# Two-layer trunk: gated recurrence, attention and convolved feed-forward blocks

A Trainium2 kernel in Tile, and a series of changes to it. Each change is traced through the code, then its result is given.

The kernel runs a recurrent mixer over 8 heads and a windowed attention mixer, each followed by a gated feed-forward block with a short convolution, on 1024 tokens of width 1024. The projections and feed-forward products split each fp32 operand into a high and a low fp32r part and issue three TensorE matmuls into PSUM; the feed-forward products use seven block products in the manner of Strassen. VectorE and ScalarE evacuate banks and, with GpSimd, do elementwise work, while DMAs stage weights and spill `gd`, `bsd`, `ynd` and `h2d` to DRAM tiles. Generators spawned on `Order` interleave the slower chains with the matmul stream as the code is traced. The framework derives semaphores from recorded tile accesses, and `tc.manual_schedule` blocks fix the order on the engines they list.

## The inputs

The reference program's inputs, by name, type and shape:

~~~text
x: float32 [1, 1024, 1024]
hgrn_w_in: float32 [1, 1024, 4096]
hgrn_lb_logits: float32 [2, 1024]
hgrn_gnorm_w: float32 [1, 128]
hgrn_w_out: float32 [1, 1024, 1024]
swa_w_q: float32 [1, 1024, 1024]
swa_sinks: float32 [1, 16]
swa_w_out: float32 [1, 1024, 1024]
shared_w_kv: float32 [1024, 512]
rel_bias: float32 [32, 16]
ffn_w_in: float32 [2, 1024, 5632]
ffn_conv_w: float32 [2, 3, 5632]
ffn_conv_b: float32 [2, 5632]
ffn_w_out: float32 [2, 2816, 1024]
ln_mix_g: float32 [2, 1024]
ln_mix_b: float32 [2, 1024]
ln_ffn_g: float32 [2, 1024]
ln_ffn_b: float32 [2, 1024]
~~~

## The kernel

This version passes the check below. Parts that the changes do not touch are left out, as marked.

~~~python
from contextlib import ExitStack, nullcontext
import numpy as np
import concourse.bass as bass
import concourse.tile as tile
from concourse import mybir
from concourse._compat import with_exitstack
from concourse.masks import make_identity
F32 = mybir.dt.float32
F32R = mybir.dt.float32r
U8 = mybir.dt.uint8
AF = mybir.ActivationFunctionType
ALU = mybir.AluOpType
P = 128
S = 1024
D = 1024
NB = S // P
KC = D // P
BL = 32
NH = 8
FF = 2816
NF = FF // P
ALPHA = float(4.0 ** 0.25)
LN_EPS = 1e-5
RMS_EPS = 1e-6
NEG = -3.0e38
BUCKETS = (list(range(16)) + [16] * 3 + [17] * 2 + [18] * 3 + [19] * 3 + [20] * 4 + [21] * 4
# ... lines 27 to 44 left out
    def __init__(self):
        self.t = 0.0
        self.chains = []
# ... lines 48 to 58 left out
    def tick(self):
        for task in sorted(self.chains, key=lambda k: k[0]):
            if task[0] <= self.t:
                self.step(task)
    def finish(self, tasks):
        for task in tasks:
            while task[1] is not None:
                self.step(task)
@with_exitstack
def trunk(ctx: ExitStack, tc: tile.TileContext, a: dict, out: bass.AP):
    nc = tc.nc
    PS = bass.MemoryType.PSUM
    od = Order()
    EN = mybir.EngineType
    cp = ctx.enter_context(tc.tile_pool(name="cp", bufs=1))
    sm = ctx.enter_context(tc.tile_pool(name="sm", bufs=2))
    rp = ctx.enter_context(tc.tile_pool(name="rp", bufs=1))
    mmp = ctx.enter_context(tc.tile_pool(name="mmp", bufs=4, space=PS))
    axp = ctx.enter_context(tc.tile_pool(name="axp", bufs=2, space=PS))
    drp = ctx.enter_context(tc.tile_pool(name="drp", bufs=1, space=bass.MemoryType.DRAM))
    cp.tile([P, 224], F32, name="pad0")
    T = cp.tile([P, 2, KC, S], F32R, name="T")
    HL = cp.tile([P, 12 * 1024], F32R, name="HL")
    ident = cp.tile([P, P], F32, name="ident")
    nhalf = cp.tile([P, 1], F32, name="nhalf")
    par = cp.tile([P, 81], F32, name="par")
    cwt = cp.tile([P, 2, 4, 2 * NF], F32, name="cwt")
    lbt = cp.tile([P, 2, NH], F32, name="lbt")
    msk = cp.tile([P, 7 * BL + P], U8, name="msk")
    cp.tile([P, 120], F32, name="pad1")
    h2d = drp.tile([P, 8, D], F32, name="h2d")
    ynd = drp.tile([P, 8, D], F32, name="ynd")
    gd = drp.tile([P, NF, S], F32, name="gd")
    rbd = drp.tile([16, 2 * P], F32, name="rbd")
    lmd = drp.tile([2, 2, D], F32, name="lmd")
    bsd = [drp.tile([P, FF // 256, 2, D], F32, name=f"bsd{l}") for l in range(2)]
    def psmm():
        return mmp.tile([P, 512], F32, name="psmm")
    def psax():
        return axp.tile([P, 1024], F32, name="psax")
    def urgent():
        return tc.high_priority(offset=300)
    ring = {"hl": 4, "raw": 0}
    tail = {}
    raw_tiles = [rp.tile([P, 1024], F32, name=f"raw{i}") for i in range(3)]
    def hl_at(i):
        return HL[:, 2048 * i:2048 * (i + 1)].rearrange("p (h n) -> p h n", h=2)
    def hl_slot(j):
        return hl_at(j // 2)[:, j % 2, :]
    def load(loads):
        raw = raw_tiles[ring["raw"] % 3]
        ring["raw"] += 1
        for view, src in loads(raw):
            nc.sync.dma_start(view, src)
        return raw
    def low_part(lo, src, hi, eng):
        make = lambda e: e.tensor_tensor(lo, src, hi.bitcast(F32), op=ALU.subtract)
        if isinstance(eng, list):
# ... lines 117 to 123 left out
    def split_raw(raw, eng=None):
        ring["hl"] += 1
        return split_into(hl_at((ring["hl"] - 1) % 6), raw, eng)
    def unit(loads, eng=None):
        return split_raw(load(loads), eng)
    def col_unit(w, c0, eng=None):
        wv = w.rearrange("(kc p) c -> p kc c", p=P)
        hl = unit(lambda r: [(r.rearrange("p (k c) -> p k c", k=KC), wv[:, :, c0:c0 + P])], eng)
        return hl.rearrange("p h (k c) -> p h k c", k=KC)
    def mm3(ps, st, mv, start, stop, n=512, group=True):
        free = dict(skip_group_check=not group)
        nc.tensor.matmul(ps, st(0), mv(0), start=start, stop=False, **free)
        nc.tensor.matmul(ps, st(0), mv(1), start=False, stop=False, **free)
        nc.tensor.matmul(ps, st(1), mv(0), start=False, stop=stop, **free)
        od.t += 3 * n / 2365.0
    def mm32(ps, lhsT, rhs, start=True, stop=True, cost=0.218, **kw):
        nc.tensor.matmul(ps, lhsT, rhs, start=start, stop=stop, **kw)
        od.t += cost
    def tr(ps, src):
        nc.tensor.transpose(ps, src, ident)
        od.t += 0.109
    def proj_T(hl, half, ps):
        for kc in range(KC):
            mm3(ps, lambda i: hl[:, i, kc, :], lambda i: T[:, i, kc, half * 512:(half + 1) * 512],
                kc == 0, kc == KC - 1)
            od.tick()
    def proj_tok(us, tp, ps):
        for i in range(2):
            for kc in range(KC):
                mm3(ps[:, i * 256:(i + 1) * 256], lambda j: T[:, j, kc, (2 * tp + i) * P:(2 * tp + i + 1) * P],
                    lambda j: us[kc // 4][:, j, kc % 4, :], kc == 0, kc == KC - 1, n=256)
                od.tick()
    def split(hi, lo, src, eng=None):
        nc.scalar.copy(hi, src)
        return low_part(lo, src, hi, eng)
    def split_scaled(hi, lo, src, scale):
        nc.scalar.activation(hi, src, AF.Copy, scale=scale)
        nc.vector.scalar_tensor_tensor(lo, src, scale, hi.bitcast(F32), op0=ALU.mult, op1=ALU.subtract)
    half_stats = {}
    def ln_half(tb, i):
        if tb not in half_stats:
            half_stats[tb] = sm.tile([P, 2, 6], F32, name="st", bufs=8)
        nc.vector.bn_stats(half_stats[tb][:, i, :], Y[:, tb, i * 512:(i + 1) * 512])
    def ln_stats(tb):
        st = half_stats.pop(tb)
        mv = sm.tile([P, 2], F32, name="mv")
        rs = sm.tile([P, 1], F32, name="rs")
# ... lines 171 to 181 left out
    def ln_by_rows(tb, rows, dst, n=1):
        y = Y[:, tb, :]
        mv, rs = ln_stats(tb)
        parts = [slice(h * D // n, (h + 1) * D // n) for h in range(n)]
        for hs in parts:
            nc.vector.scalar_tensor_tensor(y[:, hs], y[:, hs], mv[:, 0:1], rows[0][:, hs],
                                           op0=ALU.subtract, op1=ALU.mult)
        for hs in parts:
            made = nc.vector.scalar_tensor_tensor(y[:, hs], y[:, hs], rs, rows[1][:, hs], op0=ALU.mult, op1=ALU.add)
            nc.sync.dma_start(dst[:, hs], y[:, hs])
        return made
# ... lines 193 to 196 left out
    def Y_to_T(h0, h1, t0, t1, eng=None):
        ts = slice(t0 * P, t1 * P)
        split(T[:, 0, h0:h1, ts], T[:, 1, h0:h1, ts], Y[:, h0:h1, ts], eng)
# ... lines 200 to 205 left out
    def late_load(rows, u):
        return load(out_loads(rows, 1, (2 * u, 2 * u + 1)))
# ... lines 208 to 210 left out
    def out_late(us, raw, u, TX):
# ... lines 212 to 214 left out
        for b in range(2):
            us.append(place[:, b * 1024:(b + 1) * 1024].rearrange("p (h n) -> p h n", h=2))
    def out_part(ps, us, tb, kcs, first=0, last=KC - 1):
        for kc in kcs:
            mm3(ps, lambda j: T[:, j, kc, tb * P:(tb + 1) * P], lambda j: us[kc][:, j, :], kc == first, kc == last)
            od.tick()
    def out_proj(us, begun, raws, rows, resid, ff, ln):
        tasks, late = [], []
        for tb in range(NB):
            nc.sync.dma_start(Y[:, tb, :], resid(tb))
        ff.row_loads()
        for tb, ps in enumerate(begun):
            out_part(ps, us, tb, [KC - 1])
        for dh in range(2):
            if dh:
                ff.weights(1)
            for tb in range(NB):
                if dh == 0 and tb < 4:
                    out_late(late, raws[tb], tb, ff.TX)
                    if tb == 0:
                        raws.append(late_load(rows, 3))
                elif dh == 0 and tb == 4:
                    ff.weights(0)
                if dh:
                    tb = (tb + 4) % NB
                if dh == 0 and tb < len(begun):
                    ps = begun[tb]
                else:
                    ps = psmm()
                    out_part(ps, late if dh else us, tb, range(KC))
                y = Y[:, tb, dh * 512:(dh + 1) * 512]
                with urgent() if dh else nullcontext():
                    nc.vector.scalar_tensor_tensor(y, y, ALPHA, ps, op0=ALU.mult, op1=ALU.add)
                    ln_half(tb, dh)
                if dh == 1:
                    tasks.append(od.spawn(ln(tb)))
                    od.tick()
        return tasks
# ... lines 253 to 257 left out
    class Up:
        def __init__(self, l, pool, rx):
            self.l, self.rx = l, rx
            self.wv = a["ffn_w_in"][l].rearrange("(kc p) c -> p kc c", p=P)
            first = pool.tile([P, 2, 2, 4, 512], F32R, name="TX")
            self.pair = first
            self.TX = [first[:, 0], first[:, 1], pool.tile([P, 2, 4, 512], F32R, name="TZ")]
# ... lines 265 to 308 left out
        def weight_load(self, fc):
            whole = lambda j: (hl_slot(j) if j < 12 else tail["R"][:, j - 12, :])
            ws = [whole((0 if fc % 2 else 8) + i) for i in range(7)]
            if fc == 2:
                ws[6] = whole(7)
            self.W[fc] = ws
            blocks = lambda i, h: ws[2 * i + h].rearrange("p (b n) -> p b n", b=2)
            r1, r2 = [], []
            for r in (r1, r2):
                j = self.pieces % 4 if fc > 1 else (1, 0, 2, 1)[self.pieces]
                self.pieces += 1
                r.append(Y[:, 7, :] if j == 3 else self.rx[j])
            r1, r2 = [r[0].rearrange("p (b n) -> p b n", b=2) for r in (r1, r2)]
            b11, b21, b12, b22 = r1[:, 0], r1[:, 1], r2[:, 0], r2[:, 1]
            for dst, r, c in ((b11, 0, 0), (b21, 1, 0), (b12, 0, 1), (b22, 1, 1)):
                c0 = (fc + c * NF) * P
                nc.sync.dma_start(dst.rearrange("p (k c) -> p k c", k=4), self.wv[:, 4 * r:4 * r + 4, c0:c0 + P])
            self.raw[fc] = blocks, r1, r2
# ... lines 327 to 338 left out
        def weight_steps(self, fc):
            blocks, r1, r2 = self.raw.pop(fc)
            b11, b21, b12, b22 = r1[:, 0], r1[:, 1], r2[:, 0], r2[:, 1]
            ws = self.W[fc]
            split(blocks(0, 0), blocks(0, 1), r1)
            split(ws[6][:, :512], ws[6][:, 512:], b22)
            tt(b11, b12, b11, op=sub)
            tt(b12, b22, b12, op=sub)
            tt(b22, b22, b11, op=sub)
            tt(b21, b21, b22, op=sub)
            yield
            split(blocks(1, 0), blocks(1, 1), r1, self.lows)
            yield
            split(blocks(2, 0), blocks(2, 1), r2, self.lows if fc else None)
        def down_load(self):
            if not self.sums:
                return
            i, q = divmod(self.sums[0], 2)
            self.own = Y[:, 6, :].rearrange("p (k b n) -> p k b n", k=2, b=2)
            for k in range(2):
                row = (k * (FF // 256) + i) * P
                nc.sync.dma_start(self.own[:, k], self.quarter(a["ffn_w_out"][self.l][row:row + P, :], q))
        def quarter(self, rows, q):
            return rows.rearrange("p (b q n) -> p b q n", b=2, q=2)[:, :, q, :]
        def down_sums(self):
            if not self.sums:
                return
            i, q = divmod(self.sums.pop(0), 2)
            (b11, b12), (b21, b22) = [(self.own[:, k, 0], self.own[:, k, 1]) for k in range(2)]
            for x, y, z in ((b11, b12, b11), (b12, b22, b12), (b22, b22, b11), (b21, b21, b22)):
                tt(x, y, z, op=sub)
            for k in range(2):
                nc.sync.dma_start(self.quarter(bsd[self.l][:, i, k, :], q), self.own[:, k])
        def product(self, p, fc, ps, first=True, group=True):
            TX = self.TX
            moving = {1: lambda j, k: T[:, j, k, :512], 2: lambda j, k: T[:, j, 4 + k, :512],
                      3: lambda j, k: TX[1][:, j, k, :], 4: lambda j, k: T[:, j, 4 + k, 512:],
                      5: lambda j, k: T[:, j, k, 512:], 6: lambda j, k: TX[0][:, j, k, :],
                      7: lambda j, k: TX[2][:, j, k, :]}[p]
            block = {1: 0, 2: 1, 5: 2, 4: 3, 7: 4, 6: 5, 3: 6}[p]
            ws = self.W[fc]
            fixed = lambda j, k: (ws[6][:, 512 * j + 128 * k:512 * j + 128 * k + 128] if block == 6 else
                                  ws[block // 2 * 2 + j][:, 512 * (block % 2) + 128 * k:512 * (block % 2) + 128 * k + 128])
            for k in range(4):
                mm3(ps, lambda j: fixed(j, k), lambda j: moving(j, k), first and k == 0, k == 3, group=group)
                od.tick()
            return ps
        def chained(self, p, fc, banks):
            A, B, M = [banks.get(i) for i in (1, 2, 5)]
            C = Y[:, 2 * (fc % 2):2 * (fc % 2) + 2, :]
            C11, C21, C12, C22 = C[:, 0, :512], C[:, 0, 512:], C[:, 1, :512], C[:, 1, 512:]
            self.product(p, fc, {2: B, 5: M, 3: M}.get(p, A), first=p in (1, 2, 5), group=p == 2)
            ahead, lows = self.ahead, self.lows
            if p == 3:
                tt(C12, C12, M, op=add)
                self.second = self.convolve(3, fc, C)
                if fc + 2 < NF:
                    self.ahead = ahead = self.weight_steps(fc + 2)
                    next(ahead)
                if fc + 3 < NF:
                    self.weight_load(fc + 3)
                self.down_load()
            elif p == 6:
                nc.scalar.copy(C12, A)
                next(self.second)
                next(ahead, None)
                next(self.second)
            elif p == 7:
                nc.scalar.copy(C22, A)
                tt(C22, C22, M, op=add)
                next(ahead, None)
                while lows:
                    lows.pop(0)()
                if fc in (6, 9, 12, 15):
                    self.down_sums()
                    self.down_load()
            elif p == 2:
                tt(C11, C11, B, op=add)
                next(self.second, None)
            elif p == 4:
                nc.scalar.copy(C21, A)
                self.silu = self.convolve(4, fc, C)
                next(self.silu)
                self.down_sums()
                if fc == NF - 1:
                    next(self.silu)
                    next(self.silu, None)
            elif p == 1:
                nc.scalar.copy(C11, A)
                next(self.silu)
                next(self.silu, None)
        def begun(self, p, fc, ps, banks):
            C = Y[:, 2 * (fc % 2):2 * (fc % 2) + 2, :]
            C11, C21, C12, C22 = C[:, 0, :512], C[:, 0, 512:], C[:, 1, :512], C[:, 1, 512:]
            if p in (1, 6, 7, 4):
                with urgent():
                    nc.scalar.copy({1: C11, 6: C12, 7: C22, 4: C21}[p], ps)
            if p in (2, 3):
                tt(C11 if p == 2 else C12, C11 if p == 2 else C12, ps, op=add)
# ... lines 438 to 443 left out
        def collect(self, p, fc, ps):
            C = Y[:, 2 * (fc % 2):2 * (fc % 2) + 2, :]
# ... lines 446 to 461 left out
        def convolve(self, p, fc, C):
            l, part = self.l, 0 if p == 4 else 1
            ci = fc + part * NF
            u, ca = C[:, part, :], Y[:, 4 + fc % 2, :]
            c = (C[:, 0, :] if fc > 1 else Y[:, 6, :]) if part else ca
            nc.scalar.activation(c, u, AF.Identity, bias=cwt[:, l, 3, ci:ci + 1], scale=cwt[:, l, 2, ci:ci + 1])
            yield
            for sh in (1, 2):
                nc.vector.scalar_tensor_tensor(c[:, sh:], u[:, :S - sh], cwt[:, l, 2 - sh, ci:ci + 1],
                                               c[:, sh:], op0=ALU.mult, op1=ALU.add)
            yield
            if part == 0:
                nc.scalar.activation(c, c, AF.Silu)
            else:
                tt(ca, ca, c, op=ALU.mult)
                nc.sync.dma_start(gd[:, fc, :], ca)
        def run(self, ready, down):
            od.finish(ready[:4])
            tiles = [psax(), psax()]
            ax = [tiles[i % 2][:, i // 2 * 512:(i // 2 + 1) * 512] for i in range(4)]
            for (p, fc), ps in zip([(p, fc) for p in (4, 5) for fc in range(2)], ax):
                self.product(p, fc, ps, group=p == 4)
            for tb in range(4):
                while tb not in self.turned:
                    od.step(ready[4 + tb])
            with tc.issue_after(self.made.ins), tc.issue_after(self.cast.ins):
                od.finish(ready[4:])
            self.last()
            mm = [psmm() for _ in range(4)]
            self.pairs = [mm, ax]
            for (p, fc), ps in zip([(p, fc) for p in (1, 2) for fc in range(2)], mm):
                self.collect(p, fc, self.product(p, fc, ps, group=p == 2))
            for p in (6, 7):
                for fc in range(2):
                    self.collect(p, fc, self.product(p, fc, mm[fc], first=False, group=False))
                    if p == 7:
                        self.collect(4, fc, ax[fc])
                        self.collect(5, fc, ax[2 + fc])
            self.weights(2)
            banks, n = mm[2:] + ax[:2] + mm[:2] + ax[2:], 0
            held = {}
            todo = [(1, 2), (3, 0), (3, 1)]
            todo += [(p, 2) for p in (2, 6, 5, 7)] + [(1, 3), (4, 2), (3, 2)]
            for fc in range(3, NF):
                todo += [(p, fc) for p in (6, 5, 7, 2, 4)] + [(1, fc + 1)] * (fc < NF - 1) + [(3, fc)]
            for p, fc in todo:
                if p == 1 and fc == 3:
                    self.weights(3)
                    self.weight_load(4)
                    self.weight_load(5)
                if p in (1, 2, 5) and fc > 1:
                    held.setdefault(fc, {})[p] = banks[n % 8]
                    n += 1
                if fc < 2:
                    self.collect(p, fc, self.product(p, fc, ax[2 + fc], first=False, group=False))
                elif fc == 2 or fc == 3 and p == 1:
                    own = held[fc].get({6: 1, 7: 1, 4: 1, 3: 5}.get(p, p))
                    self.product(p, fc, own, first=p in (1, 2, 5), group=p == 2)
                    self.begun(p, fc, own, held[fc])
                    if p == 3:
                        self.second = iter([0, 0])
                        self.ahead = self.weight_steps(4)
                        next(self.ahead)
                        self.down_load()
                else:
                    with tc.manual_schedule(engines={EN.PE, EN.Activation, EN.DVE}):
                        self.chained(p, fc, held[fc])
                if fc == NF - 1 and p in (5, 2, 4):
                    down.ahead.append(down.operands(0, len(down.ahead)))
            for _ in self.second:
                pass
    class Down:
        H = NF // 2
        ORDER = [1, 2, 5, 6, 7, 3, 4]
        def __init__(self, l, raw):
            self.last = l == 1
            self.w, self.sums, self.tasks, self.ahead = a["ffn_w_out"][l], bsd[l], [], []
            self.raw = list(raw)
        def begin(self, pool, banks):
            self.banks = banks
            self.R = pool.tile([P, 2, self.H, 512], F32, name="R")
            n = len(self.ahead) % 3
            self.raw = self.raw[:3 - n] + [pool.tile([P, 1024], F32, name="rd")] + self.raw[3 - n:]
        def block_a(self, dst, k, ar, ac):
            nc.sync.dma_start(dst, gd[:, ac * self.H + k, ar * 512:(ar + 1) * 512])
        def block_b(self, dst, k, br, bc):
            f0 = (br * self.H + k) * P
            nc.sync.dma_start(dst, self.w[f0:f0 + P, bc * 512:(bc + 1) * 512])
        def sum_b(self, dst, k, t):
            i, j = {1: (0, 0), 3: (0, 1), 4: (1, 0), 2: (1, 1)}[t]
            nc.sync.dma_start(dst, self.sums[:, k, i, j * 512:(j + 1) * 512])
        def operands(self, i, k):
            p = self.ORDER[i]
            R = self.R[:, :, k, :] if i > 1 else None
            x = self.raw[0].rearrange("p (b n) -> p b n", b=2)
            self.raw = self.raw[1:] + self.raw[:1]
            if p == 1:
                self.block_a(x[:, 0], k, 0, 0)
                self.block_b(x[:, 1], k, 0, 0)
            elif p == 2:
                self.block_a(x[:, 0], k, 0, 1)
                self.block_b(x[:, 1], k, 1, 0)
            elif p == 5:
                self.block_a(R[:, 0], k, 1, 0)
                self.block_a(x[:, 0], k, 1, 1)
                self.sum_b(R[:, 1], k, 1)
                tt(R[:, 0], R[:, 0], x[:, 0], op=add)
                x = R
            elif p == 6:
                self.block_a(x[:, 0], k, 0, 0)
                self.sum_b(R[:, 1], k, 2)
                tt(R[:, 0], R[:, 0], x[:, 0], op=sub)
                x = R
            elif p == 7:
                self.block_a(x[:, 0], k, 1, 1)
                self.sum_b(x[:, 1], k, 3)
                tt(x[:, 0], x[:, 0], R[:, 0], op=sub)
            elif p == 3:
                self.block_a(x[:, 0], k, 0, 1)
                self.block_b(x[:, 1], k, 1, 1)
                tt(x[:, 0], x[:, 0], R[:, 0], op=sub)
            else:
                self.block_a(x[:, 0], k, 1, 1)
                self.sum_b(x[:, 1], k, 4)
            slots = {3: [10, 11, 12, 13, 14, 2, 7, 8, 9, 0, 1], 4: [6, 3, 4, 5, 2, 0, 1, 6, 3, 4, 5]}
            j = slots[p][k] if p in slots and not self.last else (i * self.H + k) % 15
            j = (j + 4) % 7 if j < 7 else j
            if j < 6:
                hl = hl_at(j)
            elif j == 6:
                hl = tail["R"][:, :2, :]
            else:
                hl = T[:, (j - 7) // 4, (j - 7) % 4 * 2:(j - 7) % 4 * 2 + 2, :]
            hl = hl.rearrange("p h (b n) -> p h b n", b=2)
            split(hl[:, 0], hl[:, 1], x)
            return hl
        def evacuate(self, p, tb, ps, ln):
            lo, hi = [Y[:, t, :].rearrange("p (h n) -> p h n", h=2) for t in (tb, tb + 4)]
            both = ps.unsqueeze(1).to_broadcast([P, 2, 512])
            if p == 1:
                for y in (lo, hi):
                    nc.vector.scalar_tensor_tensor(y, y, ALPHA, both, op0=ALU.mult, op1=ALU.add)
            elif p in (6, 7):
                tt(hi, hi, both, op=add)
            for y in {2: [lo[:, 0]], 5: [lo[:, 1], hi[:, 1]], 6: [lo[:, 1]], 3: [lo[:, 1]], 4: [hi[:, 0]]}.get(p, []):
                tt(y, y, ps, op=add)
            if p in (2, 3, 4, 7):
                ln_half(tb if p in (2, 3) else tb + 4, 0 if p in (2, 4) else 1)
            if p in (3, 4):
                task = ln(tb if p == 3 else tb + 4, self)
                if task is not None:
                    self.tasks.append(od.spawn(task))
        def product(self, i, ln):
            p, H = self.ORDER[i], self.H
            banks = self.banks[i % 2]
            hls, late = dict(enumerate(self.ahead)) if i == 0 else {}, H - (4 if p == 4 or self.last and p == 3 else 5)
            if self.last and p == 4:
                late = 0
            held = []
            steps = [(k, tb) for k in range(late) for tb in range(4)]
            for k, tb in steps + [(k, tb) for tb in range(4) for k in range(late, H)]:
                if k not in hls:
                    hls[k] = self.operands(i, k)
                hl = hls[k]
                mm3(banks[tb], lambda j: hl[:, j, 0, tb * P:(tb + 1) * P], lambda j: hl[:, j, 1, :],
                    k == 0, k == H - 1)
                od.tick()
                if k == H - 1:
                    if i < 2:
                        self.later.append(lambda p=p, tb=tb: self.evacuate(p, tb, banks[tb], ln))
                    elif i == 3 or self.last and p == 3:
                        held.append(tb)
                        if tb > 1:
                            self.evacuate(p, held.pop(0), banks[tb - 2], ln)
                    else:
                        self.evacuate(p, tb, banks[tb], ln)
                yield
            for tb in held:
                self.evacuate(p, tb, banks[tb], ln)
        def run(self, end_rows, ln):
            self.later = [lambda tb=tb: nc.sync.dma_start(Y[:, tb, :], ynd[:, tb, :]) for tb in (0, 4, 1, 5, 2, 6, 3, 7)]
            for i in range(7):
                for n, _ in enumerate(self.product(i, ln)):
                    if n % 4 == 3 and 44 * i + n > 8 and self.later:
                        self.later.pop(0)()
                    if i == 5 and n == 20:
                        row_tiles([self.free_rows(j) for j in range(2)], *end_rows)
            return self.tasks
        def free_rows(self, j):
            return self.R[:, 0, 2 * j:2 * j + 2, :].rearrange("p a n -> p (a n)")
    x = a["x"][0]
    w_in = a["hgrn_w_in"][0]
    w_iv = w_in.rearrange("(kc p) c -> p kc c", p=P)
    hod = drp.tile([P, 6, S], F32, name="hod")
    ctx.enter_context(tc.tile_pool(name="rpad", bufs=1, side="right")).tile([P, 8], F32, name="rpad")
    with tc.tile_pool(name="hp", bufs=1, reuse_waits="tile") as hp:
        def v_load(h, u):
            return load(lambda r: [(r.rearrange("p (k c) -> p k c", k=4),
                                    w_iv[:, 4 * u:4 * u + 4, 2 * D + h * P:2 * D + (h + 2) * P])])
# ... lines 661 to 663 left out
        VT, GT = {}, {}
        state = {"first": -1, "turned": -1, "summed": -1, "wide": -1, "done": -1, "values": 1, "projected": -1}
        def v_block(us, tp):
            if tp == 0:
                VT[0] = hp.tile([P, 2, NB, P], F32, name="V")
# ... lines 669 to 674 left out
        one = hp.tile([P, P], F32, name="one")
        nc.gpsimd.memset(one, 1.0)
        A = hp.tile([P, NB, P], F32, name="A")
        nc.gpsimd.memset(A, 0.0)
        Ab = hp.tile([P, NB, BL], F32, name="Ab")
        nc.gpsimd.memset(Ab, 0.0)
        xpool = ExitStack()
        X = xpool.enter_context(tc.tile_pool(name="xp", bufs=1, side="right", reuse_waits="tile")).tile(
            [P, NB, D], F32, name="X")
        XF = {tb: hp.tile([P, S], F32, name=n) for tb, n in enumerate(("kp", "og", "gt1", "gt2", "qp", "tot", "St", "kd"))}
        with tc.tile_pool(name="ep", bufs=1, reuse_waits="tile") as ep:
            pr = ep.tile([81, P], F32, name="pr")
            turned_x = {}
            def x_load(tb):
                nc.sync.dma_start(X[:, tb, :], x[tb * P:(tb + 1) * P, :])
# ... lines 690 to 706 left out
            def x_copy(tb):
                nc.vector.tensor_copy(XF[tb], copies[tb])
# ... lines 709 to 716 left out
            warm = sm.tile([P, 1], F32, name="warm")
            mf = hp.tile([P, 7 * BL + P], F32, name="fg")
# ... lines 719 to 763 left out
            lm = ep.tile([P, NH], F32, name="lm")
            le = ep.tile([P, 2, NH], F32, name="le")
# ... lines 766 to 780 left out
        def conv_params():
            yield 290.0
            crs = []
            for l in range(2):
                for k in range(2):
                    cr = hp.tile([88, P], F32, name="cr", bufs=4)
# ... lines 787 to 791 left out
            rb = hp.tile([32, 16], F32, name="rb")
            nc.sync.dma_start(rb, a["rel_bias"])
            oh = hp.tile([32, 2 * P], F32, name="oh")
# ... lines 795 to 801 left out
            rl = hp.tile([16, 2 * P], F32, name="oh")
# ... lines 803 to 807 left out
        SX = {}
        for p in (3, 6):
            SX[p] = pools[p].enter_context(tc.tile_pool(name=f"sx{p}", bufs=1, side="right", reuse_waits="tile")).tile(
# ... lines 811 to 825 left out
        N = len(pairs)
# ... lines 827 to 843 left out
        def two(t):
            return t.rearrange("p (b n) -> p b n", b=2)
# ... lines 846 to 854 left out
        def load_second(n):
            half_load(pieces[n][1], columns(n)[1])
# ... lines 857 to 864 left out
        def first_split(n):
            split_two(n, 1, 2, pieces[n][0])
# ... lines 867 to 874 left out
        def third_split(n):
            split_two(n, 7, 6, pieces[n][2])
        def second_split(n):
            split_two(n, 5, 4, pieces[n][0])
        def last_split(n):
            split_one(n, 3, pieces[n][1][:, 1])
# ... lines 881 to 886 left out
        def job(key, *fs):
            jobs.setdefault(key, []).extend(fs)
# ... lines 889 to 910 left out
        def product(n, p):
            kind, h = pairs[n]
            if p == 1:
                bank[n] = {1: psmm()}
                if kind == "fq":
                    assert state["first"] >= h - 1
                    dest[n] = hp.tile([P, S], F32, name="fg"), hp.tile([P, S], F32, name="qs")
                elif kind == "g":
                    dest[n] = [hp.tile([P, S], F32, name=f"gt{(h + i) % 3}") for i in range(2)]
                    GT[h], GT[h + 1] = dest[n]
                else:
                    VT[h // 2] = hp.tile([P, 2, NB, P], F32, name="V")
# ... lines 923 to 936 left out
            M = bank[n].get(5)
            with urgent():
# ... lines 939 to 951 left out
                elif p == 2:
                    tt(D0[:, H0], D0[:, H0], ps, op=add)
                    if kind == "fq":
                        while state["turned"] < h - 1:
                            od.step(chain)
                        state["kp"] = hp.tile([P, S], F32, name="kp")
# ... lines 958 to 987 left out
        def recur(h, qs, fg, kp):
            SP = {0: (7.5, 4.4, 4.4, 2.8, 2.8, 3.2, 8.0), NH - 1: (7.0, 4.2, 4.2, 2.4, 2.6, 2.6, 8.0)}.get(
                h, (7.0, 5.0, 5.0, 2.8, 2.8, 3.2, 8.0))
            qp = hp.tile([P, S], F32, name="qp")
            tot = hp.tile([P, S], F32, name="tot")
            def column_sums(ps, r, n):
                rv = r.rearrange("p (c b t) -> p c b t", b=P // BL, t=n)
                for b in range(P // BL):
                    mm32(ps[b * BL:(b + 1) * BL], one[:, :BL], rv[:, :, b, :], cost=ps.shape[1] / 2400.0,
                         tile_position=(0, b * BL))
            def place(dst, mi, src, view=lambda t: t):
                mask = view(msk[:, mi * BL:(mi + 1) * BL])
                return nc.vector.copy_predicated(dst, mask.unsqueeze(1).to_broadcast(list(dst.shape)), src)
# ... lines 1001 to 1019 left out
            def again():
                if h < NH - 1:
                    return psax()
                if not kept:
                    kept.append(psax())
                return kept[0]
            def update(i, into=None):
                m = 1 << i
                nb = S // (2 * m)
                q, k, Tm, off = level
                nq, nk = into or (q, k)
                view = lambda t, u: t.rearrange("p (b u m) -> p b u m", u=2, m=m)[:, :, u, :]
                tv = Tm[:, off:off + 2 * nb].rearrange("p (b u) -> p b u", u=2)
                with urgent() if i else nullcontext():
                    newest[0] = nc.vector.tensor_tensor(view(nq, 1), view(q, 1),
                                                        tv[:, :, 0:1].to_broadcast([P, nb, m]), op=ALU.mult)
                    (nc.gpsimd if 0 < i and h < NH - 1 else nc.vector).tensor_tensor(view(nk, 0), view(k, 0),
                                                                  tv[:, :, 1:2].to_broadcast([P, nb, m]), op=ALU.mult)
                    if into:
                        nc.scalar.copy(view(nq, 0), view(q, 0))
                        nc.scalar.copy(view(nk, 1), view(k, 1))
                noff = 0 if i == 0 else off + 2 * nb
                last = nc.vector.tensor_tensor(tot[:, noff:noff + nb], tv[:, :, 0], tv[:, :, 1], op=ALU.mult)
                level[:] = nq, nk, tot, noff
                return last
            yield 0.0
            r0 = hp.tile([P, S], F32, name="St")
            nc.vector.tensor_tensor(r0, qs, kp, op=ALU.mult)
            nc.vector.tensor_tensor(qp, qs, fg, op=ALU.mult)
            r1 = hp.tile([P, S // 2], F32, name="kd")
            nc.vector.tensor_tensor(r1, kp[:, 0::2], qp[:, 1::2], op=ALU.mult)
            update(0)
            r2 = hp.tile([P, 2, S // 4, 2], F32, name="og" if h < NH - 1 else "gt2")
            for j in range(2):
                nc.vector.tensor_tensor(r2[:, j], kp[:, j::4].unsqueeze(2).to_broadcast([P, S // 4, 2]),
                                        qp.rearrange("p (b u) -> p b u", u=4)[:, :, 2:], op=ALU.mult)
            update(1)
            state["first"] = h
            yield SP[0]
            ps = psax()
            sums0, sums1, sums2 = ps[:, :256], ps[:, 256:384], ps[:, 512:768]
            part = lambda t: t.rearrange("p (c t) -> p c t", c=NB)
            column_sums(sums0, r0, 32)
            column_sums(sums1, r1, 16)
            column_sums(sums2, r2.rearrange("p j b u -> p (j b u)"), 16)
            scores(part(ps[:, 768:]), qp, kp)
            update(2)
            place(Ab, 0, part(sums0))
            place(Ab[:, :, 1::2], 1, part(sums1), lambda t: t[:, 1::2])
# ... lines 1069 to 1073 left out
            q2, k2 = hp.tile([P, S], F32, name="St"), hp.tile([P, S], F32, name="kd")
# ... lines 1075 to 1100 left out
            kd = hp.tile([P, S], F32, name="kd")
            with urgent():
                nc.scalar.copy(kd, ps)
            state["turned"] = h
            yield SP[4]
            while state["values"] < h:
                yield 0.3
            V = VT[h // 2][:, h % 2]
            ps = again()
            for c in range(NB - 1):
                cs = slice(c * P, (c + 1) * P)
                mm32(ps[:, cs], kd[:, cs], V[:, c, :])
            St = hp.tile([P, NB, P], F32, name="St")
            for c in range(NB - 1):
                pc = ps[:, c * P:(c + 1) * P]
                if c == 0:
                    nc.vector.tensor_copy(St[:, 1, :], pc)
                else:
                    nc.vector.scalar_tensor_tensor(St[:, c + 1, :], St[:, c, :], tot[:, off + c:off + c + 1], pc,
                                                   op0=ALU.mult, op1=ALU.add)
            yield SP[5]
            ps = again()
            for c in range(NB):
                cs = slice(c * P, (c + 1) * P)
                mm32(ps[:, cs], A[:, c, :], V[:, c, :], stop=c == 0)
                if c:
                    mm32(ps[:, cs], qp[:, cs], St[:, c, :], start=False)
            og = hp.tile([P, NB, P], F32, name="og")
            ss = sm.tile([P, NB], F32, name="ss")
            pv = ps.rearrange("p (c t) -> p c t", c=NB)
            for c in range(NB):
                nc.scalar.activation(og[:, c, :], pv[:, c, :], AF.Square, accum_out=ss[:, c:c + 1])
            nc.gpsimd.tensor_scalar(ss, ss, 1.0 / P, RMS_EPS, op0=ALU.mult, op1=ALU.add)
            nc.gpsimd.tensor_tensor(ss, ss, nhalf.to_broadcast([P, NB]), op=ALU.pow)
            nc.vector.tensor_tensor(og, pv, ss.unsqueeze(2).to_broadcast([P, NB, P]), op=ALU.mult)
# ... lines 1136 to 1160 left out
        def every_head():
            for h in range(NH):
# ... lines 1163 to 1165 left out
                for wait in task:
                    while h == NH - 2 and state["summed"] == h and wait > 0 and not tasks:
                        if state["projected"] > h:
                            tasks[h + 1] = recur(h + 1, *weights["out"].pop(h + 1))
# ... lines 1170 to 1175 left out
        chain = od.spawn(every_head())
        def begin(kind, half):
            ts = (H0, H1)[half]
            ps = psmm()
            proj_T(w0[kind], half, ps)
            if kind == "f":
                forget(first[0], ts, ps, 0)
            else:
                nc.scalar.activation(first["fqg".index(kind)][:, ts], ps, AF.Silu)
        with tc.manual_schedule(engines={EN.PE, EN.SP}):
            first = [hp.tile([P, S], F32, name=n) for n in ("fg", "qs", "gt0")]
            state["kp"] = hp.tile([P, S], F32, name="kp")
# ... lines 1188 to 1212 left out
            for n, p in seq[:-3]:
# ... lines 1214 to 1220 left out
                elif (n, p) == (N - 1, 6):
                    pools[6].close()
                    again = tc.tile_pool(name="ra", bufs=1, side="right", reuse_waits="tile")
                    RA = pools[6].enter_context(again).tile([P, 4, S], F32, name="RA")
# ... lines 1225 to 1236 left out
            GT[NH - 1] = hp.tile([P, S], F32, name="gt1")
# ... lines 1238 to 1251 left out
            heads = [hp.tile([P, S], F32, name=n) for n in ("fg", "qs")]
# ... lines 1253 to 1275 left out
    Y = ctx.enter_context(tc.tile_pool(name="yp", bufs=1, side="right", reuse_waits="tile")).tile(
        [P, 8, D], F32, name="Y")
    def ffn(l, begun, us, late, rows, resid, end_rows, ln):
        with tc.tile_pool(name=f"t{l}", bufs=1, reuse_waits="tile") as pool:
            tail["R"] = pool.tile([P, 3, 1024], F32R, name="HT")
            raws, parts = late
            down = Down(l, raws)
            with tc.tile_pool(name=f"u{l}", bufs=1, reuse_waits="tile") as pu:
                up = Up(l, pu, raws)
                lns = out_proj(us, begun, parts, rows, resid, up, up.ln)
                up.run(lns, down)
            with tc.tile_pool(name=f"d{l}", bufs=1, reuse_waits="tile") as pd:
                down.begin(pd, up.pairs)
                return down.run(end_rows, ln)
    def ln_next(tb, down):
        ln_by_rows(tb, [down.free_rows(j) for j in range(2)], h2d[:, tb, :])
        return ln_mid(tb)
    lns = ffn(0, begun, us, late, rows1, lambda tb: x[tb * P:(tb + 1) * P, :],
              (a["ln_ffn_g"][0], a["ln_ffn_b"][0]), ln_next)
    with tc.tile_pool(name="at", bufs=1, reuse_waits="tile") as at:
        K = at.tile([P, 2, 2, S], F32R, name="K")
        tri = at.tile([P, P], F32, name="tri")
        nc.scalar.dma_start(tri, a["tri"])
        sk = at.tile([P, 16], F32, name="sk")
        nc.scalar.dma_start(sk, bass.AP(tensor=a["swa_sinks"].tensor, offset=0, ap=[[0, P], [1, 16]]))
        at.tile([P, 112], F32, name="pad")
        wkv = a["shared_w_kv"]
        wkvv = wkv.rearrange("(kc p) c -> p kc c", p=P)
        Vt = at.tile([P, NB, 256], F32, name="Vt")
        Vd = at.tile([P, NB - 1, 256], F32, name="Vd")
# ... lines 1306 to 1328 left out
        W0 = at.tile([P, 2, 4, P], F32, name="W0")
        bfs = {}
        def bias_load(c):
            pp, r = divmod(c, 4)
            bfs[c] = at.tile([P, 2, P], F32, name="bf", bufs=3)
# ... lines 1334 to 1343 left out
        def q_proj(hl):
            qs, done = [], []
            yield qs, done
            for half in range(2):
                q = at.tile([P, 2, 512], F32R, name="q", bufs=3)
# ... lines 1349 to 1358 left out
        def q_split(q, ps):
            split_scaled(q[:, 0], q[:, 1], ps, 0.125)
        outs = {}
        def attend(c, bp, q):
# ... lines 1363 to 1375 left out
            XS = at.tile([P, 2, 2, 144], F32, name="X", bufs=4)
            X, XS = XS[:, :, :, :P], XS[:, :, :, :P + 1]
# ... lines 1378 to 1390 left out
            nm = sm.tile([P, 2, 2], F32, name="nm")
            dn = sm.tile([P, 2, 2], F32, name="dn")
# ... lines 1393 to 1405 left out
            W = W0 if bp % 2 else Y[:, NB - 1, :].rearrange("p (k g s) -> p k g s", k=2, g=4)
# ... lines 1407 to 1459 left out
        with tc.manual_schedule(engines={EN.PE, EN.Activation, EN.DVE, EN.Pool}):
# ... lines 1461 to 1477 left out
            nc.scalar.activation(sm.tile([P, 1], F32, name="warm"), nhalf, AF.Exp)
# ... lines 1479 to 1552 left out
            for tb in range(4, 6):
                out_part(begun[tb], us, tb, range(7))
    def ln_end(tb, down):
        ln_by_rows(tb, [down.free_rows(j) for j in range(2)], out[0, tb * P:(tb + 1) * P, :], 2 if tb == NB - 1 else 1)
    ffn(1, begun, us, late, rows2, lambda tb: h2d[:, tb, :], (a["ln_ffn_g"][1], a["ln_ffn_b"][1]), ln_end)
_INS = ["x", "hgrn_w_in", "hgrn_lb_logits", "hgrn_gnorm_w", "hgrn_w_out", "swa_w_q", "swa_sinks", "swa_w_out",
        "shared_w_kv", "rel_bias", "ffn_w_in", "ffn_conv_w", "ffn_conv_b", "ffn_w_out",
        "ln_mix_g", "ln_mix_b", "ln_ffn_g", "ln_ffn_b"]
def build(arrays):
    import concourse.bacc as bacc
    nc = bacc.Bacc("TRN2", target_bir_lowering=False, num_devices=1, dynamic_dma_scratch_size=1024)
    aps = {n: nc.dram_tensor(f"in_{n}_dram", v.shape, mybir.dt.from_np(v.dtype), kind="ExternalInput").ap()
           for n, v in arrays.items()}
    out = nc.dram_tensor("out_0_dram", (1, S, D), F32, kind="ExternalOutput").ap()
# ... lines 1567 to 1577 left out
~~~

## The check

Each version is built for the chip and then run in the instruction-level simulator with its race detector on. The run must end, and the outputs must be finite and agree with the reference within bounds. A version can fail by a data race (a PSUM bank conflict among them), a semaphore race, a deadlock, NaN or inf, wrong values, a read of memory that it has not written, or a refusal by the build. The simulator fills memory that was never written with NaN and refuses most reads of bytes that still belong to an earlier tile. Tile gives a tile its slot at its first write; tiles of one tag take their slots in the order in which the code first writes them, while other ready work may be reordered; a deadlock over slots is found when the kernel is built.

## Change 1, to the kernel above

This one passes the check and is taken as given; a later change starts from it.

~~~diff
--- before.py
+++ after.py
@@ -474,7 +474,7 @@
                 nc.scalar.activation(c, c, AF.Silu)
             else:
                 tt(ca, ca, c, op=ALU.mult)
-                nc.sync.dma_start(gd[:, fc, :], ca)
+                self.stored = nc.sync.dma_start(gd[:, fc, :], ca)
         def run(self, ready, down):
             od.finish(ready[:4])
             tiles = [psax(), psax()]
~~~

## Change 2, on top of change 1

~~~diff
--- before.py
+++ after.py
@@ -350,25 +350,22 @@
             split(blocks(1, 0), blocks(1, 1), r1, self.lows)
             yield
             split(blocks(2, 0), blocks(2, 1), r2, self.lows if fc else None)
-        def down_load(self):
-            if not self.sums:
-                return
-            i, q = divmod(self.sums[0], 2)
-            self.own = Y[:, 6, :].rearrange("p (k b n) -> p k b n", k=2, b=2)
-            for k in range(2):
-                row = (k * (FF // 256) + i) * P
-                nc.sync.dma_start(self.own[:, k], self.quarter(a["ffn_w_out"][self.l][row:row + P, :], q))
         def quarter(self, rows, q):
             return rows.rearrange("p (b q n) -> p b q n", b=2, q=2)[:, :, q, :]
-        def down_sums(self):
+        def down_sums(self, at):
             if not self.sums:
                 return
             i, q = divmod(self.sums.pop(0), 2)
-            (b11, b12), (b21, b22) = [(self.own[:, k, 0], self.own[:, k, 1]) for k in range(2)]
+            own = Y[:, 6, :].rearrange("p (k b n) -> p k b n", k=2, b=2)
+            with tc.issue_after(at.ins):
+                for k in range(2):
+                    row = (k * (FF // 256) + i) * P
+                    nc.gpsimd.dma_start(own[:, k], self.quarter(a["ffn_w_out"][self.l][row:row + P, :], q))
+            (b11, b12), (b21, b22) = [(own[:, k, 0], own[:, k, 1]) for k in range(2)]
             for x, y, z in ((b11, b12, b11), (b12, b22, b12), (b22, b22, b11), (b21, b21, b22)):
-                tt(x, y, z, op=sub)
+                nc.gpsimd.tensor_tensor(x, y, z, op=sub)
             for k in range(2):
-                nc.sync.dma_start(self.quarter(bsd[self.l][:, i, k, :], q), self.own[:, k])
+                nc.gpsimd.dma_start(self.quarter(bsd[self.l][:, i, k, :], q), own[:, k])
         def product(self, p, fc, ps, first=True, group=True):
             TX = self.TX
             moving = {1: lambda j, k: T[:, j, k, :512], 2: lambda j, k: T[:, j, 4 + k, :512],
@@ -397,29 +394,27 @@
                     next(ahead)
                 if fc + 3 < NF:
                     self.weight_load(fc + 3)
-                self.down_load()
             elif p == 6:
                 nc.scalar.copy(C12, A)
                 next(self.second)
                 next(ahead, None)
                 next(self.second)
             elif p == 7:
-                nc.scalar.copy(C22, A)
+                done = nc.scalar.copy(C22, A)
                 tt(C22, C22, M, op=add)
                 next(ahead, None)
                 while lows:
                     lows.pop(0)()
                 if fc in (6, 9, 12, 15):
-                    self.down_sums()
-                    self.down_load()
+                    self.down_sums(done)
             elif p == 2:
                 tt(C11, C11, B, op=add)
                 next(self.second, None)
             elif p == 4:
-                nc.scalar.copy(C21, A)
+                done = nc.scalar.copy(C21, A)
                 self.silu = self.convolve(4, fc, C)
                 next(self.silu)
-                self.down_sums()
+                self.down_sums(done)
                 if fc == NF - 1:
                     next(self.silu)
                     next(self.silu, None)
@@ -522,7 +517,6 @@
                         self.second = iter([0, 0])
                         self.ahead = self.weight_steps(4)
                         next(self.ahead)
-                        self.down_load()
                 else:
                     with tc.manual_schedule(engines={EN.PE, EN.Activation, EN.DVE}):
                         self.chained(p, fc, held[fc])
@@ -537,7 +531,8 @@
             self.last = l == 1
             self.w, self.sums, self.tasks, self.ahead = a["ffn_w_out"][l], bsd[l], [], []
             self.raw = list(raw)
-        def begin(self, pool, banks):
+        def begin(self, pool, banks, after):
+            self.after = after
             self.banks = banks
             self.R = pool.tile([P, 2, self.H, 512], F32, name="R")
             n = len(self.ahead) % 3
@@ -598,13 +593,14 @@
         def evacuate(self, p, tb, ps, ln):
             lo, hi = [Y[:, t, :].rearrange("p (h n) -> p h n", h=2) for t in (tb, tb + 4)]
             both = ps.unsqueeze(1).to_broadcast([P, 2, 512])
-            if p == 1:
-                for y in (lo, hi):
-                    nc.vector.scalar_tensor_tensor(y, y, ALPHA, both, op0=ALU.mult, op1=ALU.add)
-            elif p in (6, 7):
-                tt(hi, hi, both, op=add)
-            for y in {2: [lo[:, 0]], 5: [lo[:, 1], hi[:, 1]], 6: [lo[:, 1]], 3: [lo[:, 1]], 4: [hi[:, 0]]}.get(p, []):
-                tt(y, y, ps, op=add)
+            with urgent():
+                if p == 1:
+                    for y in (lo, hi):
+                        nc.vector.scalar_tensor_tensor(y, y, ALPHA, both, op0=ALU.mult, op1=ALU.add)
+                elif p in (6, 7):
+                    tt(hi, hi, both, op=add)
+                for y in {2: [lo[:, 0]], 5: [lo[:, 1], hi[:, 1]], 6: [lo[:, 1]], 3: [lo[:, 1]], 4: [hi[:, 0]]}.get(p, []):
+                    tt(y, y, ps, op=add)
             if p in (2, 3, 4, 7):
                 ln_half(tb if p in (2, 3) else tb + 4, 0 if p in (2, 4) else 1)
             if p in (3, 4):
@@ -1111,13 +1107,11 @@
                 cs = slice(c * P, (c + 1) * P)
                 mm32(ps[:, cs], kd[:, cs], V[:, c, :])
             St = hp.tile([P, NB, P], F32, name="St")
-            for c in range(NB - 1):
-                pc = ps[:, c * P:(c + 1) * P]
-                if c == 0:
-                    nc.vector.tensor_copy(St[:, 1, :], pc)
-                else:
-                    nc.vector.scalar_tensor_tensor(St[:, c + 1, :], St[:, c, :], tot[:, off + c:off + c + 1], pc,
-                                                   op0=ALU.mult, op1=ALU.add)
+            with urgent():
+                nc.vector.tensor_copy(St[:, 1, :], ps[:, :P])
+                for c in range(1, NB - 1):
+                    nc.vector.scalar_tensor_tensor(St[:, c + 1, :], St[:, c, :], tot[:, off + c:off + c + 1],
+                                                   ps[:, c * P:(c + 1) * P], op0=ALU.mult, op1=ALU.add)
             yield SP[5]
             ps = again()
             for c in range(NB):
@@ -1285,7 +1279,7 @@
                 lns = out_proj(us, begun, parts, rows, resid, up, up.ln)
                 up.run(lns, down)
             with tc.tile_pool(name=f"d{l}", bufs=1, reuse_waits="tile") as pd:
-                down.begin(pd, up.pairs)
+                down.begin(pd, up.pairs, up.stored)
                 return down.run(end_rows, ln)
     def ln_next(tb, down):
         ln_by_rows(tb, [down.free_rows(j) for j in range(2)], h2d[:, tb, :])
~~~

The change moves the `down_sums` loads, subtractions and stores to GpSimd without the earlier preload, marks evacuations and the `St` scan urgent, and passes `up.stored` to `Down.begin`. Two things are to be checked: whether every use of `Y[:, 6, :]` is ordered against `convolve` and the neighbouring `down_sums` calls, and whether every quarter of `bsd` is written before `sum_b` reads it.

`convolve` names row 6 only in `c = (C[:, 0, :] if fc > 1 else Y[:, 6, :]) if part else ca`, so only for `fc` 0 and 1. `C` covers rows 0 to 3, `ca` rows 4 and 5, `weight_load` row 7. `down_sums` runs only from `chained`, which starts at `fc` 3. Each call that finds `self.sums` not empty loads `own`, subtracts in place four times and stores it, all as recorded accesses of the tile `Y`. The framework therefore orders load, subtractions and stores, and the next call's load behind these stores. All operands of the subtractions lie in SBUF, which GpSimd can reach.

`bsd` is filled by 11 x 2 = 22 pairs of `i` and `q`. Pops stay at the same calls as in the version it starts from: `p == 4` for `fc` 3 to 21 gives 19, and `p == 7` gives 4, so 23 calls behind the empty-list guard. `down_load` never popped, so the same quarters are written. `sum_b` runs only for `i` of 2 or more; the operands made inside `Up.run` use `ORDER[0]`, which is 1. `bsd` is a tile too, so each `sum_b` waits for its stores. `for _ in self.second:` sets `stored` before `begin`.

Verdict: it passes the check.

Result: the version passed the check.

## Change 3, on top of change 2

~~~diff
--- before.py
+++ after.py
@@ -136,6 +136,17 @@
         nc.tensor.matmul(ps, st(0), mv(1), start=False, stop=False, **free)
         nc.tensor.matmul(ps, st(1), mv(0), start=False, stop=stop, **free)
         od.t += 3 * n / 2365.0
+    def mm3_rows(pss, st, mv, start, stop):
+        first = [start, start]
+        halves = [slice(0, 64), slice(64, 128)]
+        for t in range(2):
+            for i, j in ((0, 0), (0, 1), (1, 0)):
+                for g in range(2):
+                    u = g ^ t
+                    nc.tensor.matmul(pss[u], st(u, i)[halves[g]], mv(j)[halves[g]], start=first[u],
+                                     stop=stop and t == 1 and i == 1, skip_group_check=True)
+                    first[u] = False
+        od.t += 6 * 512 / 2390.0
     def mm32(ps, lhsT, rhs, start=True, stop=True, cost=0.218, **kw):
         nc.tensor.matmul(ps, lhsT, rhs, start=start, stop=stop, **kw)
         od.t += cost
@@ -614,13 +625,16 @@
             if self.last and p == 4:
                 late = 0
             held = []
-            steps = [(k, tb) for k in range(late) for tb in range(4)]
-            for k, tb in steps + [(k, tb) for tb in range(4) for k in range(late, H)]:
+            steps = [(k, t2) for k in range(late) for t2 in (0, 2)]
+            for k, t2, e in [(k, t2, e) for k, t2 in steps + [(k, t2) for t2 in (0, 2) for k in range(late, H)]
+                             for e in range(2)]:
+                tb = t2 + e
                 if k not in hls:
                     hls[k] = self.operands(i, k)
                 hl = hls[k]
-                mm3(banks[tb], lambda j: hl[:, j, 0, tb * P:(tb + 1) * P], lambda j: hl[:, j, 1, :],
-                    k == 0, k == H - 1)
+                if e == 0:
+                    mm3_rows(banks[t2:t2 + 2], lambda u, j: hl[:, j, 0, (t2 + u) * P:(t2 + u + 1) * P],
+                             lambda j: hl[:, j, 1, :], k == 0, k == H - 1)
                 od.tick()
                 if k == H - 1:
                     if i < 2:
@@ -635,7 +649,10 @@
             for tb in held:
                 self.evacuate(p, tb, banks[tb], ln)
         def run(self, end_rows, ln):
-            self.later = [lambda tb=tb: nc.sync.dma_start(Y[:, tb, :], ynd[:, tb, :]) for tb in (0, 4, 1, 5, 2, 6, 3, 7)]
+            def row_load(tb):
+                with tc.issue_after(self.after.ins):
+                    nc.sync.dma_start(Y[:, tb, :], ynd[:, tb, :])
+            self.later = [lambda tb=tb: row_load(tb) for tb in (0, 4, 1, 5, 2, 6, 3, 7)]
             for i in range(7):
                 for n, _ in enumerate(self.product(i, ln)):
                     if n % 4 == 3 and 44 * i + n > 8 and self.later:
@@ -1026,11 +1043,17 @@
                 nq, nk = into or (q, k)
                 view = lambda t, u: t.rearrange("p (b u m) -> p b u m", u=2, m=m)[:, :, u, :]
                 tv = Tm[:, off:off + 2 * nb].rearrange("p (b u) -> p b u", u=2)
+                aside = 0 < i < 6 + (h == 0) and h < NH - 1 and (h or i > 1)
+                def scale_k():
+                    (nc.gpsimd if aside else nc.vector).tensor_tensor(
+                        view(nk, 0), view(k, 0), tv[:, :, 1:2].to_broadcast([P, nb, m]), op=ALU.mult)
                 with urgent() if i else nullcontext():
+                    if i == 6 and h:
+                        scale_k()
                     newest[0] = nc.vector.tensor_tensor(view(nq, 1), view(q, 1),
                                                         tv[:, :, 0:1].to_broadcast([P, nb, m]), op=ALU.mult)
-                    (nc.gpsimd if 0 < i and h < NH - 1 else nc.vector).tensor_tensor(view(nk, 0), view(k, 0),
-                                                                  tv[:, :, 1:2].to_broadcast([P, nb, m]), op=ALU.mult)
+                    if i != 6 or not h:
+                        scale_k()
                     if into:
                         nc.scalar.copy(view(nq, 0), view(q, 0))
                         nc.scalar.copy(view(nk, 1), view(k, 1))
@@ -1039,17 +1062,18 @@
                 level[:] = nq, nk, tot, noff
                 return last
             yield 0.0
-            r0 = hp.tile([P, S], F32, name="St")
-            nc.vector.tensor_tensor(r0, qs, kp, op=ALU.mult)
-            nc.vector.tensor_tensor(qp, qs, fg, op=ALU.mult)
-            r1 = hp.tile([P, S // 2], F32, name="kd")
-            nc.vector.tensor_tensor(r1, kp[:, 0::2], qp[:, 1::2], op=ALU.mult)
-            update(0)
-            r2 = hp.tile([P, 2, S // 4, 2], F32, name="og" if h < NH - 1 else "gt2")
-            for j in range(2):
-                nc.vector.tensor_tensor(r2[:, j], kp[:, j::4].unsqueeze(2).to_broadcast([P, S // 4, 2]),
-                                        qp.rearrange("p (b u) -> p b u", u=4)[:, :, 2:], op=ALU.mult)
-            update(1)
+            with urgent() if h == 0 else nullcontext():
+                r0 = hp.tile([P, S], F32, name="St")
+                nc.vector.tensor_tensor(r0, qs, kp, op=ALU.mult)
+                nc.vector.tensor_tensor(qp, qs, fg, op=ALU.mult)
+                r1 = hp.tile([P, S // 2], F32, name="kd")
+                nc.vector.tensor_tensor(r1, kp[:, 0::2], qp[:, 1::2], op=ALU.mult)
+                update(0)
+                r2 = hp.tile([P, 2, S // 4, 2], F32, name="og" if h < NH - 1 else "gt2")
+                for j in range(2):
+                    nc.vector.tensor_tensor(r2[:, j], kp[:, j::4].unsqueeze(2).to_broadcast([P, S // 4, 2]),
+                                            qp.rearrange("p (b u) -> p b u", u=4)[:, :, 2:], op=ALU.mult)
+                update(1)
             state["first"] = h
             yield SP[0]
             ps = psax()
~~~

The change computes the down products two banks at a time with half-depth matmuls in `mm3_rows`, queues the row loads behind `self.after`, and adjusts `update` and head 0's priorities. Two things are to be checked: whether the two row halves in `mm3_rows` accumulate into each of `pss` without conflicting writes to one bank, and whether head 0's urgent tiles `St`, `kd` and `og` can obtain their slots.

In `mm3_rows`, `g` picks the half of the contraction rows and `u = g ^ t` picks the bank. With `t` 0, rows 0-63 go to `pss[0]` and rows 64-127 to `pss[1]`; with `t` 1 the banks swap. The last matmul of `t` 0 is pair (1, 0), `g` 1: rows 64-127 into `pss[1]`. The next one is `t` 1, pair (0, 0), `g` 0: rows 0-63 into `pss[1]`. Both write 128 partitions by 512 columns.

Only their place on the PE queue separates them. The Trainium skill's page on PSUM states that different row tiles may not access one bank at the same time and that software must synchronise them; its TensorE page has row tiles run concurrently. The first call, at `k` 0 on `banks[0:2]`, already overlaps two writes to `pss[1]`. Consecutive `k` for one `t2` repeat this on `pss[0]`, but later.

`r0`, `r1` and `r2` take three different tags in their printed order, and `urgent()` cannot permute one tag's first writes. The bank conflict decides: two unordered PE writes race.

Verdict: it fails with a data race.

Result: the version failed with a data race.

~~~text
PsumBankConflict: PSUM bank conflict (core 0): PE WRITE(psmm_5337) and the earlier PE WRITE(psmm_5337) both use PSUM bank 2, partitions 0-31, and nothing orders them: the earlier instruction is PE instruction #5348 and engine PE is only synchronized with PE instructions through #5306. PSUM collision: two Tensor Engine matmuls from different row tiles (stationary operands at SBUF partitions 64 and 0, tiling mode 64x128) write the same PSUM bank quadrant (partitions 0-127 and 0-127) without ordering. The PE array runs different row tiles of one tiling mode concurrently; on trn2 this is NRT error 1004 (PSUM_COLLISION) at 4 or more fp32 columns per matmul and silently wrong sums at 1-2 columns. Order the two with a semaphore wait, or put them on different banks. (neuron-cc's scheduler fences such pairs, in a pass concourse does not run; Tile serializes the accesses to each PSUM bank.)
[cut]
~~~

## Change 4, on top of change 2

~~~diff
--- before.py
+++ after.py
@@ -136,6 +136,17 @@
         nc.tensor.matmul(ps, st(0), mv(1), start=False, stop=False, **free)
         nc.tensor.matmul(ps, st(1), mv(0), start=False, stop=stop, **free)
         od.t += 3 * n / 2365.0
+    def mm3_rows(pss, st, mv, start, stop):
+        first = [start, start]
+        halves = [slice(0, 64), slice(64, 128)]
+        for t in range(2):
+            for i, j in ((0, 0), (0, 1), (1, 0)):
+                for g in range(2):
+                    u = g ^ t
+                    nc.tensor.matmul(pss[u], st(u, i)[halves[g]], mv(j)[halves[g]], start=first[u],
+                                     stop=stop and t == 1 and i == 1, skip_group_check=True)
+                    first[u] = False
+        od.t += 6 * 512 / 2390.0
     def mm32(ps, lhsT, rhs, start=True, stop=True, cost=0.218, **kw):
         nc.tensor.matmul(ps, lhsT, rhs, start=start, stop=stop, **kw)
         od.t += cost
@@ -614,8 +625,10 @@
             if self.last and p == 4:
                 late = 0
             held = []
-            steps = [(k, tb) for k in range(late) for tb in range(4)]
-            for k, tb in steps + [(k, tb) for tb in range(4) for k in range(late, H)]:
+            steps = [(k, t2) for k in range(late) for t2 in (0, 2)]
+            for k, t2, e in [(k, t2, e) for k, t2 in steps + [(k, t2) for t2 in (0, 2) for k in range(late, H)]
+                             for e in range(2)]:
+                tb = t2 + e
                 if k not in hls:
                     hls[k] = self.operands(i, k)
                 hl = hls[k]
@@ -635,7 +648,10 @@
             for tb in held:
                 self.evacuate(p, tb, banks[tb], ln)
         def run(self, end_rows, ln):
-            self.later = [lambda tb=tb: nc.sync.dma_start(Y[:, tb, :], ynd[:, tb, :]) for tb in (0, 4, 1, 5, 2, 6, 3, 7)]
+            def row_load(tb):
+                with tc.issue_after(self.after.ins):
+                    nc.sync.dma_start(Y[:, tb, :], ynd[:, tb, :])
+            self.later = [lambda tb=tb: row_load(tb) for tb in (0, 4, 1, 5, 2, 6, 3, 7)]
             for i in range(7):
                 for n, _ in enumerate(self.product(i, ln)):
                     if n % 4 == 3 and 44 * i + n > 8 and self.later:
@@ -1039,17 +1055,18 @@
                 level[:] = nq, nk, tot, noff
                 return last
             yield 0.0
-            r0 = hp.tile([P, S], F32, name="St")
-            nc.vector.tensor_tensor(r0, qs, kp, op=ALU.mult)
-            nc.vector.tensor_tensor(qp, qs, fg, op=ALU.mult)
-            r1 = hp.tile([P, S // 2], F32, name="kd")
-            nc.vector.tensor_tensor(r1, kp[:, 0::2], qp[:, 1::2], op=ALU.mult)
-            update(0)
-            r2 = hp.tile([P, 2, S // 4, 2], F32, name="og" if h < NH - 1 else "gt2")
-            for j in range(2):
-                nc.vector.tensor_tensor(r2[:, j], kp[:, j::4].unsqueeze(2).to_broadcast([P, S // 4, 2]),
-                                        qp.rearrange("p (b u) -> p b u", u=4)[:, :, 2:], op=ALU.mult)
-            update(1)
+            with urgent() if h == 0 else nullcontext():
+                r0 = hp.tile([P, S], F32, name="St")
+                nc.vector.tensor_tensor(r0, qs, kp, op=ALU.mult)
+                nc.vector.tensor_tensor(qp, qs, fg, op=ALU.mult)
+                r1 = hp.tile([P, S // 2], F32, name="kd")
+                nc.vector.tensor_tensor(r1, kp[:, 0::2], qp[:, 1::2], op=ALU.mult)
+                update(0)
+                r2 = hp.tile([P, 2, S // 4, 2], F32, name="og" if h < NH - 1 else "gt2")
+                for j in range(2):
+                    nc.vector.tensor_tensor(r2[:, j], kp[:, j::4].unsqueeze(2).to_broadcast([P, S // 4, 2]),
+                                            qp.rearrange("p (b u) -> p b u", u=4)[:, :, 2:], op=ALU.mult)
+                update(1)
             state["first"] = h
             yield SP[0]
             ps = psax()
~~~

The change adds `mm3_rows` without calling it, walks the down products' row blocks in pairs, queues the `ynd` loads behind `self.after`, and makes head 0's opening products urgent. Two things are to be checked: whether each of `banks` receives all its `k` steps before `evacuate` reads it, and whether the first writes of `St`, `kd` and `og` can obtain their slots under the raised priority.

`H` is 11, and each entry of the new list still runs one `mm3` on `banks[tb]`, with `tb = t2 + e`. The first part gives `k` below `late` to `tb` 0, 1, 2, 3 as before; the second gives `k` from `late` to 10 to banks 0 and 1 alternately, then 2 and 3. Each bank gets all 11 steps once, ascending, and its `k == H - 1` branch follows that matmul. `held` still receives 0, 1, 2, 3, so `banks[tb - 2]` matches the popped block. Delayed evacuations of `p` 2 now end at `n` 3 of `i` 2, while `banks[1]` is next written at `i` 3. `row_load` adds an edge only to a store traced earlier.

In the urgent block, `r0`, `r1` and `r2` make one first write each, of tags `St`, `kd` and `og`, in unchanged code order. Priority reorders only ready work, never one tag's first writes. `manual_schedule` there fixes PE and SP, while this block is VectorE work, apart from the GpSimd product of `update(1)`. Dependences and slot hand-overs of this block thus equal those of the version it starts from, so it adds no circle of waits.

Verdict: it passes the check.

Result: the version passed the check.
